# A change to a kernel

A Trainium2 kernel in raw Bass. Each change is traced through the code before it is run; then its result is given, and at the end why.

## The inputs

From the reference program:

~~~python
D_MODEL = 1024
BATCH = 1
SEQ = 1024
DEPTH = 2
DEC_BATCH = 1
DEC_SEQ = 64
PAST_LEN = 512
CHUNK = 64
HEAD_DIM = 64
SB_WIDTH = D_MODEL // 2
SB_HEADS = SB_WIDTH // HEAD_DIM
SGU_WIDTH = D_MODEL // 2
SGU_GROUPS = 8
SGU_GROUP_DIM = SGU_WIDTH // SGU_GROUPS
SGU_CHUNK = 128
QBLK = 128
IN_WIDTH = 3 * SB_WIDTH + 2 * SGU_WIDTH
MIX_WIDTH = SB_WIDTH + SGU_WIDTH
SSM_GROUP = 16
SSM_GROUPS = D_MODEL // SSM_GROUP
SSM_STATE = 64
STEP_MIN = 1e-3
STEP_MAX = 1e-1
_FFN_RAW = (8 * D_MODEL + 2) // 3
FFN_HIDDEN = ((_FFN_RAW + 255) // 256) * 256
N_AB = (DEPTH + 1) // 2
N_SSM = DEPTH // 2
RMS_EPS = 1e-6
kernel_name = 'stream_sb_gmlp_s5_step'
~~~

The reference program's inputs, by name, type and shape:

~~~text
x_prompt: float32 [1, 1024, 1024]
x_sample: float32 [1, 64, 1024]
cache_sb_k: float32 [1, 1, 512, 8, 64]
cache_sb_v: float32 [1, 1, 512, 8, 64]
state_ssm_re: float32 [1, 1, 64, 64]
state_ssm_im: float32 [1, 1, 64, 64]
norm_mix: float32 [2, 1024]
norm_ffn: float32 [2, 1024]
norm_final: float32 [1024]
ab_w_in: float32 [1, 1024, 2560]
sgu_w: float32 [1, 8, 128, 128]
sgu_b: float32 [1, 8, 128]
ab_w_out: float32 [1, 1024, 1024]
ssm_lam_re: float32 [1, 64, 64]
ssm_lam_im: float32 [1, 64, 64]
ssm_log_step: float32 [1, 64]
ssm_b_re: float32 [1, 64, 64, 16]
ssm_b_im: float32 [1, 64, 64, 16]
ssm_c_re: float32 [1, 64, 16, 64]
ssm_c_im: float32 [1, 64, 16, 64]
ssm_d: float32 [1, 1024]
ssm_w_glu: float32 [1, 1024, 2048]
ffn_w_gate: float32 [2, 1024, 2816]
ffn_w_up: float32 [2, 1024, 2816]
ffn_w_down: float32 [2, 2816, 1024]
~~~

## The kernel

This version passes the check below. Parts that the changes do not touch are left out, as marked.

~~~python
from contextlib import ExitStack
import concourse.bass as bass
from concourse import mybir
from concourse.alu_op_type import AluOpType as ALU
F32 = mybir.dt.float32
F32R = mybir.dt.float32r
ACT = mybir.ActivationFunctionType
P = 128
D = 1024
KD = D // P
SEQ, DEC = 1024, 64
T = SEQ + DEC
TILES = [(i * P, min(P, T - i * P)) for i in range((T + P - 1) // P)]
CHUNKS = [(0, 384), (384, 384), (768, 320)]
NC = len(CHUNKS)
# ... lines 16 to 20 left out
IN_TILES = 20
# ... lines 22 to 24 left out
TOKS = [("g", j) for j in range(4)] + [("k", j) for j in range(4)] + [("c", j) for j in range(4)] + [("v", j) for j in range(4)]
# ... lines 26 to 34 left out
L = 8
NCH = T // L
CW = (L + 1) * 16
GP = 32
# ... lines 39 to 44 left out
def slot(t):
# ... lines 46 to 48 left out
def build(nc, A, O):
    with ExitStack() as ctx:
        sems = {}
        def sem(name):
            if name not in sems:
                sems[name] = ctx.enter_context(nc.semaphore(name))
            return sems[name]
# ... lines 56 to 58 left out
        def plan(off, *specs):
            got = []
            for name, shape, dt in specs:
                n = 4
                for s in shape[1:]:
                    n *= s
                assert off + n <= SIZE, (name, off + n)
                got.append(nc.alloc_sbuf_tensor_at(name, shape, dt, offset=base + off))
                off += n
            return got + [off]
# ... lines 69 to 71 left out
        raw, off_w = plan(off, ("raw", [P, 2, D], F32))
        whi, wlo, off_h = plan(off_w, ("whi", [P, 6, D], F32R), ("wlo", [P, 6, D], F32R))
        hhi, hlo, off_x = plan(off_h, ("hhi", [P, KD * T], F32R), ("hlo", [P, KD * T], F32R))
        x, off_g = plan(off_x, ("x", [P, KD * T], F32))
        off_end = off_g + 8 * T * 4
        xin, nrow, _ = plan(off_g, ("xin", [P, 4, D], F32), ("nrow", [P, P], F32))
        zst0, mg, tri0, oa = plan(off_w + 4 * D * 4, ("zst0", [P, T], F32), ("mg", [P, 2, 384], F32), ("tri0", [P, P], F32))
        assert oa <= off_w + 6 * D * 4
        zst1, bT, oa = plan(off_w + 10 * D * 4, ("zst1", [P, T], F32), ("bT", [P, 4, P], F32))
        assert oa <= off_w + 12 * D * 4
        abuf, oa = plan(off_w + 8 * D * 4, ("abuf", [P, 8, 384], F32))
        assert oa <= off_w + 10 * D * 4 + T * 4
# ... lines 84 to 90 stand in the diff
        ug = [ug0, ug1]
        zlo, _ = plan(off_g + 8 * P * 4, ("zlo", [P, T], F32R))
        tokkv, oa = plan(off_a, ("tokkv", [P, 2, 9, P], F32))
        assert oa <= off_a + 3 * 3072
        KCOL = T + 64 + PAST
        kS, qS, vv, esp, tz, sphi, tri, comp, identr, dnegr, ost, oa = plan(
            off_x, ("kS", [P, 2, KCOL], F32R), ("qS", [P, 2, 2, 576], F32R), ("vv", [P, 13, P], F32), ("esp", [P, 4, 2, 512], F32),
            ("tz", [P, 4, 2, 512], F32), ("sphi", [P, 2, 2, 512], F32R), ("tri", [P, P], F32R), ("comp", [P, P], F32R),
            ("identr", [P, P], F32R), ("dnegr", [P, P], F32R), ("ost", [P, 576], F32))
        splo, _ = plan(off_x + 4 * (2 * KCOL + 4 * 576 + 13 * P), ("splo", [P, 4, 2, 512], F32R))
# ... lines 101 to 106 stand in the diff
        assert oa <= off_x
        kA1, qA1, oa = plan(off_h + KD * T * 4, ("kA1", [P, 2, 512], F32R), ("qA1", [P, 2, 2, 512], F32R))
        assert oa <= off_h + KD * T * 4 + 6 * 576 * 4
        hB, lB, xB, oa = plan(off_x, ("hB", [P, KD * 576], F32R), ("lB", [P, KD * 576], F32R), ("xB", [P, KD * 576], F32))
        hh, hl, xh = [hA, hB], [lA, lB], [xA, xB]
        eb, bo, co_, pb, _ = plan(off_x, ("eb", [P, 2, 8, NCH], F32), ("bo", [P, 8, 2, P], F32), ("co", [P, 8, 2, CW], F32),
                                  ("pb", [P, 2, GP, L], F32))
        zt, chi, clo, _ = plan(_, ("zt", [P, 512], F32), ("chi", [P, 512], F32R), ("clo", [P, 512], F32R))
        e32, _e = plan(off_x + 2 * 8 * NCH * 4, ("e32", [P, 2, GP, 32], F32))
        assert _ <= off_g
        ct, bb, pc, sc, ek, par, pp, off_t, = plan(
            off_g + 2 * T * 4, ("ct", [P, 2, GP, 16], F32), ("bb", [P, 2, GP, 16], F32), ("pc", [P, 2, GP, L + 1], F32),
            ("sc", [P, 20, GP], F32), ("ek", [P, 2, GP, 7], F32), ("par", [P, 5, GP], F32), ("pp", [P, 5, GP], F32))
        t1, t2, _ = plan(off_t, ("t1", [P, 8 * CW], F32), ("t2", [P, 8 * CW], F32))
        assert _ <= off_end
        lt, craw, lstep, _ = plan(off_t, ("lt", [P, 5, P], F32), ("craw", [P, 2, 8, 64], F32), ("lstep", [P, 2], F32))
        (S_step, S_mag, S_lrs, S_r8, S_sin, S_cos, S_ang, S_k, S_r, S_rc, S_a, S_b, S_c, S_nr, S_cor, S_coi, *S_ef) = (
            sc[:, n, :] for n in range(20))
        eb1, oa = plan(off_x + 2 * 8 * NCH * 4 + 8 * 2 * P * 4, ("eb1", [P, 2, 8, NCH], F32))
        S_e, S_f = S_ef[0:2], S_ef[2:4]
        o_rest = off_x + 2 * KD * 576 * 4 + KD * 576 * 4
        br0, br1, btp, kt, oa = plan(o_rest, ("br0", [P, 4, 2, P], F32), ("br1", [P, 4, 2, P], F32), ("btp", [P, 4, 2, P], F32),
                                     ("kt", [P, 8, P], F32))
        br = [br0, br1]
        hp0, oa = plan(o_rest, ("hp0", [P, KD * 512], F32))
        hp1, oa = plan(o_rest, ("hp1", [P, KD * 576], F32))
        hp = [hp0, hp1]
        zrow, _ = plan(off_h + 2 * KD * 512 * 4, ("zrow", [P, 512], F32))
        o_pad, o_mst = off_h + 2 * KD * 512 * 4, off_x - 2 * 576 * 4
        p4, carry, sfin, fin, rmo, own_mark, oa = plan(
            o_pad, ("p4", [P, 5, GP], F32), ("carry", [P, 2, GP], F32), ("sfin", [P, 2, GP], F32), ("fin", [P, 4, GP], F32),
            ("rmo", [P, 16], F32), ("own_mark", [P, 8], F32))
        assert oa <= o_pad + 2048
        cp, oa = plan(o_mst, ("cp", [P, 4, 2, CW], F32))
        zb, oa = plan(o_mst, ("zb", [P, 2, 576], F32))
        fout, oa = plan(o_mst, ("fout", [P, 4, P], F32))
        u, bt, tm, ca, sh, e3, yy, vw, r8 = ([] for _ in range(9))
        for h, (o, n) in enumerate(((off_h, 64), (off_x, 72))):
            *got, oa = plan(o, (f"u{h}", [P, 2, 8, n], F32), (f"bt{h}", [P, 4, 2, P], F32), (f"tm{h}", [P, 8, P], F32),
                            (f"ca{h}", [P, 4, 2, P], F32), (f"sh{h}", [P, 2, 4, n], F32), (f"e3{h}", [P, 2, 4, n], F32),
                            (f"yy{h}", [P, 2, 8, n], F32), (f"vw{h}", [P, 8 * n], F32),
                            (f"r8{h}", [P, 4 * n], F32))
            assert oa <= (o_pad, o_rest - KD * 576 * 4)[h]
            for kept, v in zip((u, bt, tm, ca, sh, e3, yy, vw, r8), got):
                kept.append(v)
        yf0, yo, oa = plan(off_h, ("yf0", [P, KD * 512], F32), ("yo", [P, 2, D], F32))
# ... lines 153 to 158 stand in the diff
        dE = nc.dram_tensor("dE", [P, 2, GP, NCH], F32).ap()
        dB = nc.dram_tensor("dB", [P, GP, 2, P], F32).ap()
        dC = nc.dram_tensor("dC", [P, GP, 2, CW], F32).ap()
        dP = nc.dram_tensor("dP", [P, 5, GP], F32).ap()
        dBT = nc.dram_tensor("dBT", [P, GP, 2, P], F32).ap()
        dT = nc.dram_tensor("dT", [P, 2 * GP, P], F32).ap()
        xs = nc.dram_tensor("xs", [P, KD * T], F32).ap()
# ... lines 166 to 183 left out
        def load_slab(sp, t, src, i=None, b=0):
# ... lines 185 to 190 left out
        def slab_hi(act, t, left=None, count=0, i=None, b=0, per=0):
# ... lines 192 to 194 left out
            act.activation(whi[:, slot(t), :], raw[:, t % 2, :], ACT.Copy).then_inc(sem("w_hi"), 1)
# ... lines 196 to 219 left out
        def pe_single(pe, t, c, ready=None):
# ... lines 221 to 228 left out
            eight(pe, acc(v), slot(t), c, ready).then_inc(sem("acc_ready"), 1)
        def square(act, c, f):
# ... lines 231 to 234 left out
            act.activation(abuf[:, e % 8, 0:n], x[:, f * T + s:f * T + s + n], ACT.Square).then_inc(sem("n_sq"), 1)
# ... lines 236 to 246 left out
        def norm_root(act, c):
# ... lines 248 to 251 left out
            act.activation(rms[:, c % 2, 0:n], ps[:, 5 + c, 0:n], ACT.Sqrt, bias=epsb[:, 0:1], scale=1.0 / D).then_inc(sem("n_rt"), 1)
        def norm_hi(act, c, f):
# ... lines 254 to 256 left out
            act.activation(hhi[:, f * T + s:f * T + s + n], fbuf[:, e % 4, 0:n], ACT.Copy).then_inc(sem("n_hi"), 1)
# ... lines 258 to 277 left out
        def kv_taken(m):
            return sum(TOK_READS[kind] for kind, _ in TOKS[:m])
        def tok_sent(m):
            return sum(TOK_OUT[TOKS[i][0]] for i in range(m % 2, m, 2))
        def tok_pe(pe, m):
            kind, j = TOKS[m]
            if m:
                pe.wait_ge(sem("kv_used"), kv_taken(m))
# ... lines 286 to 289 left out
            else:
                t = TOK_SLAB[m]
                pe.wait_ge(sem("acc_used"), in_done(t))
                if kind == "g" and j:
                    pe.wait_ge(sem("mix_take"), NC * j)
                elif kind == "k" and j == 0:
                    pe.wait_ge(sem("mix_take"), 4 * NC)
# ... lines 297 to 299 left out
        def tok_act(act, m):
            kind, j = TOKS[m]
            act.wait_ge(sem("kv_mm"), m + 1)
            if m >= 2:
                act.wait_ge(sem(f"tok_out{m % 2}"), tok_sent(m))
                if TOKS[m - 2][0] == "g":
                    act.wait_ge(sem("mix_mm"), NC * (TOKS[m - 2][1] + 1))
                elif TOKS[m - 2][0] == "c":
                    act.wait_ge(sem("c_lo"), TOKS[m - 2][1] + 1)
            if kind == "c":
                act.activation(tokkv[:, m % 2, 0:4, :], ps[:, 0, 0:512].rearrange("p (b n) -> p b n", b=4), ACT.Copy).then_inc(sem("kv_used"), 1)
                if j:
                    act.wait_ge(sem("c_out"), 32 * j)
                act.activation(chi[:], ps[:, 0, 0:512], ACT.Copy).then_inc(sem("kv_used"), 1)
                return
            f = GELU if kind == "g" else ACT.Copy
            for b, n in ((0, 3), (1, 3), (2, 2)):
                act.activation(tokkv[:, m % 2, 3 * b:3 * b + n, :], ps[:, b, 0:n * P].rearrange("p (b n) -> p b n", b=n), f
                               ).then_inc(sem("kv_used"), 1)
            act.activation(tokkv[0:DEC, m % 2, 8, :], ps[0:DEC, 2, 256:384], f).then_inc(sem("kv_used"), 1)
        def tok_store(sp, m):
# ... lines 321 to 325 left out
            sp.wait_ge(sem("kv_used"), kv_taken(m + 1))
# ... lines 327 to 332 left out
        def cache_pool(pool, m):
            j = TOKS[m][1]
            cs = slice(j * P, (j + 1) * P)
            pool.wait_ge(sem("kv_used"), kv_taken(m + 1))
# ... lines 337 to 350 left out
        def mix_pe(pe, j):
            pe.wait_ge(sem("kv_used"), kv_taken(j + 1))
# ... lines 353 to 368 left out
        def mix_pool(pool, j):
            for c in range(NC):
# ... lines 371 to 383 left out
                pool.dma_start(mT[(4 + j) * P:(5 + j) * P, s0:s0 + n], mg[:, s % 2, 0:n]).then_inc(sem(f"mix_sent{s % 2}"), 16)
        def xg_free(eng):
            for n in range(3):
                eng.wait_ge(sem(f"prep_out{n}"), stored(12, n))
            eng.wait_ge(sem("p_out"), 16)
# ... lines 389 to 394 stand in the diff
            eng.wait_ge(sem("z_lo"), 8)
            eng.wait_ge(sem("mix_sent0"), 16 * 6)
            eng.wait_ge(sem("mix_sent1"), 16 * 6)
            for b in range(2):
                eng.wait_ge(sem(f"tok_out{b}"), tok_sent(len(TOKS) + b))
        units = []
        for half in range(2):
            for pr in range(HEADS // 2):
                for q0, w, blocks in (((0, 512, range(3, -1, -1)),), ((512, 512, range(7, -1, -1)), (SEQ, DEC, range(4, -1, -1))))[half]:
                    blocks = list(blocks)
                    for b in blocks:
# ... lines 406 to 409 left out
                        else:
                            units.append(dict(pr=pr, q0=q0, off=0, w=w, kc=SEQ if b == 4 else T + 64 + b * P,
# ... lines 412 to 449 left out
        def kq_sample(eng, p):
            kq_rows(eng, p, [(kH, kL, SEQ, SEQ, DEC), (cH, cL, 0, T + 64, PAST)], [(SEQ, 512, DEC)], kS, qS, sem("ks_in"))
# ... lines 452 to 455 left out
        def kq_first(sp):
            kq_early(sp, 0)
# ... lines 458 to 515 left out
        def at_pool_make(pool):
            xg_free(pool)
            pool.memset(vv[:, 8, :], 0.0).then_inc(sem("pool"), 1)
            pool.memset(kS[:, :, T:T + 64].bitcast(F32), 0.0).then_inc(sem("pool"), 1)
# ... lines 520 to 534 left out
        def at_act(act, i):
# ... lines 536 to 539 left out
            if 1 <= i <= NU and units[i - 1]["last"]:
# ... lines 541 to 546 left out
                else:
# ... lines 548 to 552 left out
                    act.dma_start(mT[u["pr"] * P:(u["pr"] + 1) * P, u["q0"]:u["q0"] + m], ost[:, b:b + m]).then_inc(sem(f"o_stored{b // 512}"), 16)
# ... lines 554 to 602 left out
        def at_scores(pe, i):
# ... lines 604 to 608 left out
            late = u["half"] == 0 and u["pr"] % 2
# ... lines 610 to 654 left out
        G, USES, SRC, SLOTS = [], {"a": 0, "v": 0}, [], []
# ... lines 656 to 661 left out
        def group(kind, half, c, m, slabs, layer=0):
            who = "a" if kind in ("gate", "sig", "rms") else "v"
            s, n = HCH[half][c]
            G.append(dict(kind=kind, half=half, c=c, s=s, n=n, m=m, slabs=slabs, bank=len(G) % 3, who=who, no=USES[who],
                          slot=len(SLOTS), layer=layer))
# ... lines 667 to 676 left out
        def soon(slots, **kw):
            for k, v in kw.items():
                later.setdefault(len(SLOTS) - 1 + slots, []).append((k, v))
# ... lines 680 to 769 left out
        def after_slot(layer, half):
# ... lines 771 to 783 left out
            for k, h, at in list(stage["rms"]):
                if now >= at:
# ... lines 786 to 792 left out
                    end = norm_soon(k, h, 1, 4)
# ... lines 794 to 801 left out
        for kind, layer, half, n in sequence():
# ... lines 803 to 811 left out
            for b, gs in enumerate(make(layer, half, n)):
# ... lines 813 to 821 left out
                for h in range(2):
                    f = stage["f"][h]
                    if gate and n % 2 and f is not None and f < KD and len(SLOTS) >= stage["free"][h]:
                        F = 8 * h + f
                        work["sx"] = [F]
                        stage["f"][h], stage["free"][h] = f + 1, len(SLOTS) + 5
                new_slot(gs, **work)
                for F in work.get("sx", []):
                    soon(2, sc=[F])
# ... lines 831 to 844 stand in the diff
                    soon(end + 3, yg=[F])
                    if F % KD == KD - 1:
                        for i in range(2):
                            soon(8 + i, ys=list(range(KD * (F // KD) + 4 * i, KD * (F // KD) + 4 * i + 4)))
                        stage["glu"][F // KD] = len(SLOTS) + 8
                        if F // KD:
                            soon(11, fin=[0])
                            soon(12, fst=[0])
                after_slot(layer, half)
            if stage["mix"] is not None and 0 <= stage["mix"] < len(SLOTS):
                stage["mix"] = -1
                out_b()
                stage["rms"].append((1, 1, len(SLOTS)))
            if kind == "down" and n == PARTS - 1:
                if layer == 0:
                    stage["rms"].append((2, half, len(SLOTS) + 1))
                elif half == 0:
                    soon(2, os=[0])
                    for tt in range(4):
                        soon(4 + tt, ot=[tt])
                        soon(5 + tt, oo=[tt])
        new_slot(os=[1])
        for tt in range(4, 9):
# ... lines 868 to 873 stand in the diff
            rms_of[q] = g
        q_of = {g: q for q, g in rms_of.items()}
        for q, g in rms_of.items():
            assert (G[g]["half"], G[g]["c"]) == NORMS[q][1:]
        assert step_no[0] > NU
        last_group, last_slot, first_slot, first_group = {}, {}, {}, {}
        for g in range(NG):
            for t in G[g]["slabs"]:
                last_group[t], last_slot[t] = g, G[g]["slot"]
                first_slot.setdefault(t, G[g]["slot"])
                first_group.setdefault(t, g)
        t = IN_TILES + 2
        for n, S in enumerate(SLOTS):
            S["slabs"] = []
            if t < NSLAB and (t - 4 < IN_TILES or last_slot[t - 4] < n):
# ... lines 889 to 902 left out
        for layer, half in passes:
            seen = [g for g in range(NG) if G[g]["kind"] == "down" and (G[g]["layer"], G[g]["half"]) == (layer, half)]
            for n, g in enumerate(seen):
                m_part[g] = n // (KD * len(HCH[half]))
        def hid(g):
            return hid_no[(G[g]["layer"], G[g]["half"], G[g]["m"], G[g]["c"])]
        def ring(layer, half, n):
            return (FT * passes.index((layer, half)) + n) % 3
        def used(eng, g):
            eng.wait_ge(sem("use_" + G[g]["who"]), G[g]["no"] + 1)
        def product_kept(eng, h):
            g = seconds[h]
            if G[g]["kind"] == "up":
                eng.wait_ge(sem("hid_lo"), hid(g) + 1)
            else:
                eng.wait_ge(sem("glu_res"), lin_no[g] + 1)
# ... lines 919 to 952 stand in the diff
                        load_slab(sp, t + ahead, SRC[t + ahead - IN_TILES])
                for i in S["at"]:
                    at_loads(sp, i)
                for i in S["mi"]:
                    if i == 4:
                        sp.wait_ge(sem("u_pv"), NU)
                    mst_in(sp, i)
# ... lines 960 to 975 left out
                for F in S["st"]:
                    s5_load_y(sp, F)
                for tt in S["oo"]:
                    out_store(sp, tt)
# ... lines 980 to 988 stand in the diff
                    else:
# ... lines 990 to 996 stand in the diff
                if S["at"] and other_table:
                    nc.scalar.preload_act_table_set("natural_log_exp_and_others")
# ... lines 999 to 1003 left out
                for F in S["sv"]:
# ... lines 1005 to 1009 left out
                for g in S["groups"]:
                    other_table = other_table or G[g]["kind"] in ("gate", "rms")
                    if G[g]["kind"] in ("gate", "sig"):
# ... lines 1013 to 1024 left out
                for e, g, q in S["sq"]:
# ... lines 1026 to 1034 left out
                    else:
# ... lines 1036 to 1038 left out
                        out = nsq[:, a % 2, 0:n]
                    o = cols_of(half, f, G[g]["s"], n)
# ... lines 1041 to 1049 left out
                        act.activation(hh[half][:, cols_of(half, f, s, n)], nf[:, u_ % 2, 0:n], ACT.Copy).then_inc(sem("m_hi"), 1)
                for h in S["os"]:
                    out_root(act, h)
# ... lines 1053 to 1061 stand in the diff
                    half, cs, src = mst_cut(i)
                    pool.wait_ge(sem("ms_hi"), i + 1)
                    pool.tensor_tensor(hl[half][:, cs], src, hh[half][:, cs].bitcast(F32), ALU.subtract).then_inc(sem("ms_lo"), 1)
# ... lines 1065 to 1069 left out
                for g in S["groups"]:
                    if G[g]["kind"] == "up":
                        n, half = G[g]["n"], G[g]["half"]
                        b = ring(G[g]["layer"], half, G[g]["m"])
                        o = G[g]["s"] - HALF[half][0]
# ... lines 1075 to 1077 left out
                for e, g, q in S["sq"]:
                    n = G[g]["n"]
                    if SQ[e][1]:
# ... lines 1081 to 1084 left out
                        pool.tensor_tensor(msum[:, q % 2, 0:n], msum[:, q % 2, 0:n], nsq[:, a % 2, 0:n], ALU.add).then_inc(sem("m_add"), 1)
# ... lines 1086 to 1093 left out
        def evict_dve(dve, g):
# ... lines 1095 to 1112 left out
            elif v["who"] == "v":
                dve.wait_ge(sem("g_ready"), g + 1)
                if kind == "outS" or kind == "outB":
# ... lines 1116 to 1123 stand in the diff
                    cut1 = cut2 = 0
                for i in at[:-1]:
                    at_dve_t(dve, i)
# ... lines 1127 to 1191 left out
            k, half, c = NORMS[q]
            if k == 3 or q == 6:
                act.wait_ge(sem("s_sh"), KD * (2 if k == 3 and half else 1))
# ... lines 1195 to 1206 stand in the diff
            if g >= 3:
                used(pe, g - 3)
            out = ps[:, v["bank"], 0:n]
# ... lines 1210 to 1222 left out
            for j in range(count):
# ... lines 1224 to 1251 left out
                mm = three(pe, out, slot(t), col, r1, r2, j == 0, j == count - 1)
            mm.then_inc(sem("g_ready"), 1)
# ... lines 1254 to 1262 stand in the diff
                for i in at[-1:]:
                    at_pe(pe, i)
                side = side_pe(pe, S)
                for n, g in enumerate(gs):
# ... lines 1267 to 1276 left out
                for _ in side:
# ... lines 1278 to 1328 left out
        def pre_dve(dve, f):
            dve.wait_ge(sem("s_K"), f + 1)
            if f:
                dve.wait_ge(sem("t_out"), 16 * L * f)
# ... lines 1333 to 1344 left out
        def pre_done(eng):
            eng.wait_ge(sem("bt_out"), 16 * KD)
            eng.wait_ge(sem("t_out"), 16 * L * KD)
# ... lines 1348 to 1354 left out
        def s5_load(sp, F):
# ... lines 1356 to 1358 left out
            if f == 0:
                sp.wait_ge(sem("g_ready"), max(g for g in ups if (G[g]["layer"], G[g]["half"]) == (0, h)) + 1)
# ... lines 1361 to 1383 left out
        def s5_x_pe(pe, F):
            h, f = divmod(F, KD)
            nn = NN[h]
            pe.wait_ge(sem("bt_in"), 16 * (F + 1))
            pe.wait_ge(sem(f"u_in{F % 2}"), 16 * L * (F // 2 + 1))
            if F:
                pe.wait_ge(sem("s_sh"), F)
            else:
                pe.wait_ge(sem("e_BT"), 2 * KD)
            for q in range(2):
                for j in range(4):
                    o = (4 * q + j) * nn if h == 0 else j * nn
                    for a in range(2):
                        mm = pe.matmul(ps[64 * a:64 * a + 64, 3 + (q if h else 0), o:o + nn],
# ... lines 1398 to 1403 stand in the diff
            pe.wait_ge(sem("tm_in"), 16 * (F + 1))
            pe.wait_ge(sem("ca_in"), 16 * (F + 1))
            pe.wait_ge(sem("s_sh"), F + 1)
            if F:
                pe.wait_ge(sem("e_Y"), 2 * F)
            else:
                pe.wait_ge(sem("e_K"), 2 * KD)
            for j in range(4):
                out = [ps[:, 5 + a, j * nn:(j + 1) * nn] for a in range(2)]
                for a in range(2):
                    pe.matmul(out[a], tm[h][:, 2 * j + a, :], u[h][:, F % 2, 2 * j + a, :], start=True, stop=False)
                for q in range(2):
# ... lines 1416 to 1422 stand in the diff
            act.wait_ge(sem("s_Y"), F + 1)
            if F >= 2:
                act.wait_ge(sem(f"y_stored{F % 2}"), 16 * L * (F // 2))
# ... lines 1426 to 1428 left out
        def s5_y_sp(sp, F):
# ... lines 1430 to 1432 left out
            for t in range(L):
                sp.dma_start(dY[h][f * P:(f + 1) * P, t * nn:(t + 1) * nn].rearrange("(g c) n -> c g n", c=16),
                              yy[h][16 * t:16 * t + 16, F % 2, :, :]).then_inc(sem(f"y_stored{F % 2}"), 16)
        def s5_z_sp(sp, F):
            h, f = divmod(F, KD)
            sp.wait_ge(sem(f"y_stored{F % 2}"), 16 * L * (F // 2 + 1))
# ... lines 1439 to 1449 left out
        def own(dve, ins):
            ins.then_inc(sem("sd"), 1)
            chain[1] += 1
            dve.wait_ge(sem("sd"), chain[1])
# ... lines 1454 to 1530 left out
        def fin_dve(dve):
            dve.wait_ge(sem("fin_mm"), 1)
            dve.wait_ge(sem("y_f"), 2 * KD)
            dve.tensor_copy(fout[0:GP].rearrange("p q n -> p (q n)"), ps[0:GP, 3, :]).then_inc(sem("fin_t"), 1)
        def fin_store(sp):
            sp.wait_ge(sem("fin_t"), 1)
            for q, o in enumerate(("re_p", "im_p", "re_s", "im_s")):
                sp.dma_start(O[o].rearrange("o b g p -> (o b g p)").rearrange("(j q) -> j q", q=P), fout[0:GP, q, :]).then_inc(sem("fin_out"), 16)
# ... lines 1539 to 1544 left out
        def split_act(act, i):
            h, f = divmod(i, KD)
            w = HALF[h][1]
            if f == 0:
                act.wait_ge(sem("s_Y"), KD * (h + 1))
                for b in range(2):
                    act.wait_ge(sem(f"y_stored{b}"), 16 * L * 4 * (h + 1))
# ... lines 1552 to 1579 left out
        def out_root(act, h):
            act.wait_ge(sem("y_sum"), h + 1)
            for n, q in out_rows(h):
                act.activation(rmo[0:n, q], ps[0:n, 3, q], ACT.Sqrt, bias=epsb[0:n, 0:1], scale=1.0 / D).then_inc(sem("y_root"), 1)
# ... lines 1584 to 1615 left out
        def prep_sp(sp):
            for j, (src, n) in enumerate((("ssm_lam_re", 1), ("ssm_lam_im", 2), ("state_ssm_re", 3), ("state_ssm_im", 4))):
                v = A[src].rearrange("o g p -> (o g p)" if src[0:3] == "ssm" else "o b g p -> (o b g p)")
                sp.dma_start(lt[0:GP, n, :], v.rearrange("(j q) -> j q", q=P)).then_inc(sem("par_loaded"), 16)
            sp.dma_start(lstep[0:GP, :], A["ssm_log_step"].rearrange("o (j a) -> (o j) a", a=2)).then_inc(sem("step_loaded"), 16)
# ... lines 1621 to 1631 left out
        def prep_pe_first(pe):
# ... lines 1633 to 1635 left out
            pe.wait_ge(sem("tables"), 1)
# ... lines 1637 to 1646 left out
        def prep_pe_second(pe):
            pe.wait_ge(sem("tables"), 4)
            craw_pe(pe, 3)
            pe.wait_ge(sem("ws_loaded"), 16)
            pe.wait_ge(sem("tables"), 8)
# ... lines 1652 to 1654 left out
        def prep_dve_in(dve):
            dve.wait_ge(sem("step_loaded"), 16)
            dve.tensor_copy(lt[0:GP, 0, :].rearrange("j (a p) -> j a p", a=2), lstep[0:GP, :].unsqueeze(2).to_broadcast([GP, 2, 64])
                            ).then_inc(sem("tables"), 1)
            dve.wait_ge(sem("prep_mm"), 2)
            dve.tensor_copy(par[:], ps[:, 3, 0:5 * GP].rearrange("p (n j) -> p n j", n=5)).then_inc(sem("tables"), 1)
            for q in range(4):
                dve.wait_ge(sem("prep_mm"), 3 + q)
                v = ps[0:64, q % 3, :].rearrange("p (j a c) -> p j a c", a=2, c=16)
                for a in range(2):
                    dve.tensor_scalar(ct[64 * a:64 * a + 64, q // 2, 16 * (q % 2):16 * (q % 2) + 16, :], v[:, :, a, :],
                                      (1.0, -1.0)[q // 2], None, ALU.mult).then_inc(sem("tables"), 1)
            dve.wait_ge(sem("prep_mm"), 7)
            dve.wait_ge(sem("tri0_made"), 1)
            for g in range(8):
                dve.tensor_tensor(wsT[:, g, :], ps[:, 1 + g // 4, (g % 4) * P:(g % 4 + 1) * P], tri0[:], ALU.mult).then_inc(sem("tables"), 1)
        def prep_act_scalars(act, part):
            if part == 0:
                act.wait_ge(sem("tables"), 2)
                act.activation(S_step, par[:, 0, :], ACT.Exp).then_inc(sem("pa"), 1)
            elif part == 1:
                act.wait_ge(sem("pd_exp"), 1)
                act.activation(S_mag, S_lrs, ACT.Exp).then_inc(sem("pa"), 1)
                act.activation(S_r8, S_lrs, ACT.Exp, scale=float(L)).then_inc(sem("pa"), 1)
# ... lines 1679 to 1682 left out
        def prep_dve_scalars(dve):
            def own(ins):
                ins.then_inc(sem("pd"), 1)
                chain[0] += 1
                dve.wait_ge(sem("pd"), chain[0])
# ... lines 1688 to 1696 left out
            dve.wait_ge(sem("tables"), 2)
# ... lines 1698 to 1770 left out
            def own(ins):
                ins.then_inc(sem("pd"), 1)
                chain[0] += 1
                dve.wait_ge(sem("pd"), chain[0])
# ... lines 1775 to 1810 left out
        def prep_dve_block(dve, n):
            kind, blk = BLOCKS[n]
            j0 = 8 * blk
            own, free = prep_own(dve)
            def cross(o, p_, b_, v1, v2, op0, op1):
# ... lines 1816 to 1818 left out
                free(dve.tensor_tensor(v1, p_[0], b_[1], ALU.mult))
                own(dve.tensor_tensor(v2, p_[1], b_[0], ALU.mult))
                return dve.tensor_tensor(o[1], v1, v2, op1)
            if kind == 0:
# ... lines 1823 to 1825 left out
                sh = [P, 8, 4, 32]
                p_ = [e32[:, r, j0:j0 + 8, :].unsqueeze(2).to_broadcast(sh) for r in range(2)]
                b_ = [g4[:, r, j0:j0 + 8, :].unsqueeze(3).to_broadcast(sh) for r in range(2)]
                o_ = [to[:, r, :, 0:P].rearrange("p j (q k) -> p j q k", k=32) for r in range(2)]
                v1, v2 = (t[:, 0:8 * P].rearrange("p (j q k) -> p j q k", q=4, k=32) for t in (t1, t2))
                own(cross(o_, p_, b_, v1, v2, ALU.subtract, ALU.add))
                free(dve.tensor_copy(to[:, 0, :, P:NCH], to[:, 0, :, 0:NCH - P]))
                dve.tensor_copy(to[:, 1, :, P:NCH], to[:, 1, :, 0:NCH - P]).then_inc(sem("prep_made"), 1)
            elif kind == 1:
# ... lines 1835 to 1841 stand in the diff
                cross(o_, p_, b_, v1, v2, ALU.subtract, ALU.add).then_inc(sem("prep_made"), 1)
            else:
# ... lines 1844 to 1850 stand in the diff
                cross(o_, p_, c_, v1, v2, ALU.add, ALU.subtract).then_inc(sem("prep_made"), 1)
            dve.wait_ge(sem("prep_made"), n + 1)
        def prep_pool_block(pool, n):
            kind, blk = BLOCKS[n]
            js = slice(8 * blk, 8 * blk + 8)
# ... lines 1856 to 1862 stand in the diff
            act.wait_ge(sem("acc_ready"), v + 1)
            if KIND[t] == "u":
# ... lines 1865 to 1874 left out
        def _(sp):
            for tt, (s, n) in enumerate(TILES):
# ... lines 1877 to 1880 left out
                if tt == 3:
                    for j, w in enumerate((A["norm_mix"][0], A["norm_mix"][1], A["norm_ffn"][0], A["norm_ffn"][1],
# ... lines 1883 to 1889 left out
            sp.wait_ge(sem("n_f"), KD * NC)
            sp.dma_start(xs, x[:]).then_inc(sem("x_out"), 16)
# ... lines 1892 to 1904 stand in the diff
            sp.wait_ge(sem("fin_out"), 16 * 4)
        @block.gpsimd
        def _(pool):
# ... lines 1908 to 1922 left out
            def store(t):
# ... lines 1924 to 1929 left out
                else:
                    pool.wait_ge(sem("mix_f"), 4 * NC)
                pool.tensor_tensor(zlo[:], zst[ZS[t] % 2][:], zhi[:].bitcast(F32), ALU.subtract).then_inc(sem("z_lo"), 1)
# ... lines 1933 to 1943 stand in the diff
                    store(t)
                if t == 7:
                    pool.wait_ge(sem("pp_made"), 1)
# ... lines 1947 to 1952 stand in the diff
        def _(act):
            def take(tt):
# ... lines 1955 to 1995 left out
            for t in range(2, IN_TILES):
# ... lines 1997 to 2000 left out
                if kind != "u" and z >= 2:
# ... lines 2002 to 2004 left out
                    if KIND[u] in "kq":
                        act.wait_ge(sem("z_lo"), sum(KIND[i] in "kq" for i in range(u + 1)))
                if kind == "u" and t >= 4:
                    act.wait_ge(sem("mix_f"), NC * (t // 2 - 1))
# ... lines 2009 to 2014 left out
                if kind in "kq":
                    n = sum(KIND[i] in "kq" for i in range(t))
                    act.wait_ge(sem("acc_used"), NC * (t + 1))
                    if n:
                        act.wait_ge(sem("z_stored"), 32 * n)
                    else:
                        act.wait_ge(sem("mix_f"), 4 * NC)
# ... lines 2022 to 2025 left out
        def _(dve):
# ... lines 2027 to 2054 left out
        def _(pe):
# ... lines 2056 to 2085 left out
            pe.wait_ge(sem("tables"), 18)
# ... lines 2087 to 2116 left out
~~~

## The check

Each version is built for the chip and then run in the instruction-level simulator with its race detector on. The run must end, and the outputs must be finite and agree with the reference within bounds. A version can fail by a data race, a semaphore race, a deadlock, NaN or inf, wrong values, a read of memory that it has not written, or a refusal by the build. The simulator fills memory that was never written with NaN and refuses most reads of bytes that still belong to an earlier tile.

## Change 1, to the kernel above

~~~diff
--- before.py
+++ after.py
@@ -84,7 +84,6 @@
         zst = [zst0, zst1]
         ug0, _ = plan(off_end, ("ug0", [P, T], F32))
         wsr, _ = plan(off_w + 3 * D * 4, ("wsr", [P, 8, P], F32))
-        g4, _ = plan(off_end + T * 4, ("g4", [P, 2, GP, 4], F32))
         zhi, _ = plan(off_end, ("zhi", [P, T], F32R))
         wsT, ug1, oa = plan(off_g, ("wsT", [P, 8, P], F32), ("ug1", [P, T], F32))
         assert oa <= off_g + 2 * T * 4
@@ -101,6 +100,7 @@
         ab2, fb2, oa = plan(off_a, ("ab2", [P, 2, 512], F32), ("fb2", [P, 2, 512], F32))
         nf, nsq, oa = plan(off_w + 4 * D * 4, ("nf", [P, 2, 512], F32), ("nsq", [P, 2, 512], F32))
         msum, mrm, oa = plan(off_w + 10 * D * 4, ("msum", [P, 2, 512], F32), ("mrm", [P, 512], F32))
+        ms3, oa = plan(off_w + 10 * D * 4 + 3 * 512 * 4, ("ms3", [P, 512], F32))
         hA, lA, _, rh, rl, xA, mst, oa = plan(
             off_h, ("hA", [P, KD * 512], F32R), ("lA", [P, KD * 512], F32R), ("hpad", [P, 512], F32), ("rh", [P, 3, 576], F32R),
             ("rl", [P, 3, 576], F32R), ("xA", [P, KD * 512], F32), ("mst", [P, 2, 576], F32))
@@ -153,6 +153,9 @@
         yf1, oa = plan(off_x, ("yf1", [P, KD * 576], F32))
         yf = [yf0, yf1]
         ps = ctx.enter_context(nc.psum_tensor("ps", [P, 8, 512], F32))
+        g4 = ps[:, 3, 256:512].rearrange("p (r j k) -> p r j k", r=2, k=4)
+        pbs = ps[:, 3, 0:2 * 8 * L].rearrange("p (r j k) -> p r j k", r=2, k=L)
+        pcs = ps[:, 3, 256:256 + 2 * 8 * (L + 1)].rearrange("p (r j k) -> p r j k", r=2, k=L + 1)
         kH, kL, qH, qL = (nc.dram_tensor(n, [SB, T], F32).ap() for n in ("kH", "kL", "qH", "qL"))
         cH, cL = (nc.dram_tensor(n, [SB, PAST], F32).ap() for n in ("cH", "cL"))
         mT = nc.dram_tensor("mT", [D, T], F32).ap()
@@ -389,6 +392,11 @@
             eng.wait_ge(sem("z_stored"), 32 * 8)
             eng.wait_ge(sem("c_out"), 32 * 4)
             eng.wait_ge(sem("mix_f"), 4 * NC)
+        def products_done(eng):
+            eng.wait_ge(sem("acc_ready"), NC * IN_TILES)
+            eng.wait_ge(sem("z_lo"), 8)
+            eng.wait_ge(sem("mix_sent0"), 16 * 6)
+            eng.wait_ge(sem("mix_sent1"), 16 * 6)
         def front_done(eng):
             eng.wait_ge(sem("acc_ready"), NC * IN_TILES)
             eng.wait_ge(sem("acc_used"), NC * IN_TILES)
@@ -831,14 +839,11 @@
                     soon(3, sd=[F])
                     if F % KD < KD - 1:
                         soon(4, sl=[F + 1])
+                    soon(5, sy=[F])
+                    soon(6, sv=[F])
                     if F % KD < KD - 1:
-                        soon(6, sy=[F])
-                        soon(7, sv=[F], st=[F + 1])
-                        end = 8
-                    else:
-                        soon(5, sy=[F])
-                        soon(6, sv=[F])
-                        end = 6
+                        soon(6, st=[F + 1])
+                    end = 6 if F % KD == KD - 1 else 7
                     soon(end, so=[F])
                     soon(end + 1, sz=[F])
                     soon(end + 2, sg=[F])
@@ -868,6 +873,7 @@
             new_slot(ot=[tt], oo=[tt])
         assert not later and not stage["rms"] and stage["glu"] == [-1, -1], (later, stage)
         NG = len(G)
+        FIRST_DENSE = G[0]["slot"]
         NSLAB = IN_TILES + len(SRC)
         rms_of = {NORMS.index((k, h, c)): None for k, h, c in NORMS if k < 4}
         for q, g in zip([q for q in sorted(rms_of, key=lambda q: q)], [g for g in range(NG) if G[g]["kind"] == "rms"]):
@@ -919,34 +925,38 @@
         def cols_of(half, k, s, n):
             o = k * HALF[half][1] + s - HALF[half][0]
             return slice(o, o + n)
+        def mst_at(i):
+            return {2: nsq[:, 1, :], 3: ms3}.get(i, mst[:, i % 2, :])
         def mst_in(sp, i):
             half, tile = (0, 4 + i) if i < 4 else (1, i % 8)
             s, n = HALF[half]
-            if i >= 2:
+            if i >= 4:
                 sp.wait_ge(sem("ms_lo"), i - 1)
+            if i == 2:
+                sp.wait_ge(sem("tables"), 18)
             if half and tile < 4:
                 for b in range(2):
                     sp.wait_ge(sem(f"o_stored{b}"), 16 * 4)
-            sp.dma_start(mst[:, i % 2, 0:n], mT[tile * P:(tile + 1) * P, s:s + n]).then_inc(sem(f"ms_in{i % 2}"), 16)
+            sp.dma_start(mst_at(i)[:, 0:n], mT[tile * P:(tile + 1) * P, s:s + n]).then_inc(sem(f"ms_in{i if i < 4 else i % 2}"), 16)
         def mst_cut(i):
             half, tile = (0, 4 + i) if i < 4 else (1, i % 8)
             n = HALF[half][1]
-            return half, slice(tile * n, (tile + 1) * n), mst[:, i % 2, 0:n]
+            return half, slice(tile * n, (tile + 1) * n), mst_at(i)[:, 0:n]
         xs3 = xs.rearrange("p (f t) -> p f t", f=KD)
         x_half = [xh[h][:].rearrange("p (f t) -> p f t", f=KD) for h in range(2)]
         def x_load(sp, half):
             s, n = HALF[half]
             sp.dma_start(x_half[half], xs3[:, :, s:s + n]).then_inc(sem(f"x_in{half}"), 16)
         def mid_sp(sp, ahead):
-            front_done(sp)
+            products_done(sp)
+            for i in range(4):
+                mst_in(sp, i)
+            sp.wait_ge(sem("tok_out0"), tok_sent(14))
             v_early(sp, 0)
             kq_early(sp, 1)
-            mst_in(sp, 0)
-            mst_in(sp, 1)
             x_load(sp, 0)
+            front_done(sp)
             v_early(sp, 1)
-            mst_in(sp, 2)
-            mst_in(sp, 3)
             for S in SLOTS:
                 for t in S["slabs"]:
                     if t + ahead < NSLAB:
@@ -980,9 +990,11 @@
                 for _ in S["fst"]:
                     fin_store(sp)
         def mid_act(act):
-            front_done(act)
+            products_done(act)
             other_table = True
-            for S in SLOTS:
+            for no, S in enumerate(SLOTS):
+                if no == FIRST_DENSE:
+                    front_done(act)
                 for t in S["slabs"]:
                     if t - 4 < IN_TILES:
                         slab_hi(act, t, "acc_ready", NC * (t - 3))
@@ -990,7 +1002,7 @@
                         slab_hi(act, t, "g_ready", last_group[t - 4] + 1)
                 for i in S["ms"]:
                     half, cs, src = mst_cut(i)
-                    act.wait_ge(sem(f"ms_in{i % 2}"), 16 * (i // 2 + 1))
+                    act.wait_ge(sem(f"ms_in{i if i < 4 else i % 2}"), 16 if i < 4 else 16 * (i // 2))
                     if i == 4:
                         act.wait_ge(sem("u_pv"), NU)
                     act.activation(hh[half][:, cs], src, ACT.Copy).then_inc(sem("ms_hi"), 1)
@@ -1053,9 +1065,11 @@
                 for tt in S["ot"]:
                     out_take(act, tt, 1)
         def mid_pool(pool):
-            front_done(pool)
+            products_done(pool)
             pre_zero(pool)
-            for S in SLOTS:
+            for no, S in enumerate(SLOTS):
+                if no == FIRST_DENSE:
+                    front_done(pool)
                 for t in S["slabs"]:
                     slab_lo(pool, t)
                 for i in S["ms"]:
@@ -1116,8 +1130,10 @@
                     dve.wait_ge(sem(f"x_in{half}"), 16)
                 dve.tensor_tensor(xo, out, xo, ALU.add).then_inc(sem("use_v"), 1)
         def mid_dve(dve):
-            front_done(dve)
-            for S in SLOTS:
+            products_done(dve)
+            for no, S in enumerate(SLOTS):
+                if no == FIRST_DENSE:
+                    front_done(dve)
                 gs, at = S["groups"], S["at"]
                 cut1, cut2 = len(gs) // 4, len(gs) // 2
                 if not at or len(gs) < 4:
@@ -1195,12 +1211,10 @@
         def side_pe(pe, S):
             for f in S["pre"]:
                 yield from pre_pe(pe, f)
+            for F in S["sx"]:
+                yield from s5_x_pe(pe, F)
             for F in S["sy"]:
-                s5_y_pe(pe, F)
-            for F in S["sx"]:
-                s5_x_pe(pe, F)
-            if S["sy"] or S["sx"]:
-                yield
+                yield from s5_y_pe(pe, F)
         def dense_pe(pe, g, halfway=None):
             v = G[g]
             kind, half, m, n, s = v["kind"], v["half"], v["m"], v["n"], v["s"]
@@ -1254,9 +1268,10 @@
         def mid_pe(pe):
             pe.wait_ge(sem("at_made"), 4)
             pe.wait_ge(sem("acc_used"), NC * IN_TILES)
-            pe.wait_ge(sem("kv_used"), kv_taken(len(TOKS)))
-            for S in SLOTS:
+            for no, S in enumerate(SLOTS):
                 gs, at = S["groups"], S["at"]
+                if no == FIRST_DENSE:
+                    pe.wait_ge(sem("kv_used"), kv_taken(len(TOKS)))
                 for i in at[:-1]:
                     at_pe(pe, i)
                     at_pe_rest(pe, i)
@@ -1398,6 +1413,7 @@
                                        bt[h][:, j, q, 64 * a:64 * a + 64], u[h][:, F % 2, 2 * j + a, :], start=True, stop=True,
                                        skip_group_check=True)
             mm.then_inc(sem("s_X"), 1)
+            yield
         def s5_y_pe(pe, F):
             h, f = divmod(F, KD)
             nn = NN[h]
@@ -1416,7 +1432,10 @@
                     for a in range(2):
                         r = slice(64 * a, 64 * a + 64)
                         mm = pe.matmul(out[a], ca[h][r, j, q, :], sh[h][r, q, j, :], start=False, stop=q == 1)
+                if j == 1:
+                    yield
             mm.then_inc(sem("s_Y"), 1)
+            yield
         def s5_y_act(act, F):
             h, f = divmod(F, KD)
             nn = NN[h]
@@ -1835,7 +1854,8 @@
                 if stored(n, 1):
                     dve.wait_ge(sem("prep_out1"), stored(n, 1))
                 sh = [P, 8, L, 16]
-                p_ = [pb[:, r, j0:j0 + 8, :].unsqueeze(3).to_broadcast(sh) for r in range(2)]
+                own(dve.tensor_copy(pbs, pb[:, :, j0:j0 + 8, :]))
+                p_ = [pbs[:, r].unsqueeze(3).to_broadcast(sh) for r in range(2)]
                 b_ = [bb[:, r, j0:j0 + 8, :].unsqueeze(2).to_broadcast(sh) for r in range(2)]
                 o_ = [bo[:, :, r, :].rearrange("p j (s c) -> p j s c", c=16) for r in range(2)]
                 v1, v2 = (t[:, 0:8 * P].rearrange("p (j s c) -> p j s c", s=L, c=16) for t in (t1, t2))
@@ -1844,7 +1864,8 @@
                 if stored(n, 2):
                     dve.wait_ge(sem("prep_out2"), stored(n, 2))
                 sh = [P, 8, L + 1, 16]
-                p_ = [pc[:, r, j0:j0 + 8, :].unsqueeze(3).to_broadcast(sh) for r in range(2)]
+                own(dve.tensor_copy(pcs, pc[:, :, j0:j0 + 8, :]))
+                p_ = [pcs[:, r].unsqueeze(3).to_broadcast(sh) for r in range(2)]
                 c_ = [ct[:, r, j0:j0 + 8, :].unsqueeze(2).to_broadcast(sh) for r in range(2)]
                 o_ = [co_[:, :, r, :].rearrange("p j (s c) -> p j s c", c=16) for r in range(2)]
                 v1, v2 = (t[:, 0:8 * CW].rearrange("p (j s c) -> p j s c", s=L + 1, c=16) for t in (t1, t2))
@@ -1856,7 +1877,7 @@
             pool.wait_ge(sem("prep_made"), n + 1)
             dst, src = ((dE[:, :, js, :], (eb, eb1)[blk % 2]), (dB[:, js, :, :], bo), (dC[:, js, :, :], co_))[kind]
             pool.dma_start(dst, src[:]).then_inc(sem(f"prep_out{PLACE[n]}"), 16)
-        PREP_AT = [12, 13, 14, 14, 15, 15, 16, 16, 17, 18, 19, 19]
+        PREP_AT = [(9, 0), (10, 0), (11, 0), (11, 1), (12, 1), (13, 0), (13, 1), (14, 0), (14, 1), (15, 0), (16, 0), (17, 0)]
         def in_evict(act, t, c):
             s, n = CHUNKS[c]
             v, z = IN_NO[(t, c)], ZS[t]
@@ -1892,13 +1913,13 @@
             for t in range(4, IN_TILES + 5):
                 if t < IN_TILES + 4:
                     load_slab(sp, t, in_slab(t) if t < IN_TILES else SRC[t - IN_TILES])
+                if t == IN_TILES + 2:
+                    xg_free(sp)
+                    kq_first(sp)
                 if t - 4 in TOK_AT:
                     tok_store(sp, TOK_AT.index(t - 4))
                 if t == 15 or 17 <= t < 20:
                     cache_load(sp, max(0, t - 16))
-                if t == IN_TILES + 2:
-                    xg_free(sp)
-                    kq_first(sp)
             mid_sp(sp, 2)
             sp.wait_ge(sem("y_out0"), 16 * 5)
             sp.wait_ge(sem("y_out1"), 16 * 4)
@@ -1933,11 +1954,13 @@
                 pool.dma_start(hi[j * P:(j + 1) * P, :], zhi[:].bitcast(F32)).then_inc(sem("z_stored"), 16)
                 pool.wait_ge(sem("z_lo"), n + 1)
                 pool.dma_start(lo[j * P:(j + 1) * P, :], zlo[:].bitcast(F32)).then_inc(sem("z_stored"), 16)
+            def prep_stores(t, late):
+                for n in range(12):
+                    if PREP_AT[n] == (t, late):
+                        prep_pool_block(pool, n)
             for t in range(IN_TILES):
                 slab_lo(pool, t + 2)
-                for n in range(12):
-                    if PREP_AT[n] == t:
-                        prep_pool_block(pool, n)
+                prep_stores(t, 0)
                 if 2 <= t <= 8 and t % 2 == 0:
                     mix_pool(pool, t // 2 - 1)
                 if KIND[t] in "kq":
@@ -1947,6 +1970,7 @@
                     pool.dma_start(dP, pp[:]).then_inc(sem("p_out"), 16)
                 if t in TOK_AT and TOKS[TOK_AT.index(t)][0] == "c":
                     cache_pool(pool, TOK_AT.index(t))
+                prep_stores(t, 1)
             at_pool_make(pool)
             mid_pool(pool)
         @block.scalar
~~~

### Trace

1. Hunks in order.
- `g4` leaves SBUF.
- `ms3` is added, 2048 bytes at `off_w + 10*D*4 + 6144`.
- `g4`, `pbs`, `pcs` become views of PSUM bank 3, columns 256:512, 0:128 and 256:400.
- `products_done` is a shorter `front_done`.
- S5 scheduling: `sy`, `sv`, `st` and `so` each come one slot earlier when F is not the last of a half.
- `FIRST_DENSE` is added.
- `mst_at`/`mst_in`/`mst_cut`: four buffers and `ms_in0..3`.
- `mid_sp` is reordered; act, pool and dve wait `products_done`, then `front_done` at the first dense slot; PE delays its `kv_used` wait.
- `side_pe` runs x before y, with yields.
- Kinds 1 and 2 copy `pb`/`pc` to PSUM.
- `PREP_AT` holds tuples; Pool stores move earlier.
- SP runs `xg_free`, `kq_first` before the token store at t = 22.

2. Shapes of the PSUM views. `g4`: 256 = 2·32·4. `pbs`: 2·8·8 = 128. `pcs`: 2·8·9 = 144, ending at 400. All are fp32 in one 2 KiB bank. `own(dve.tensor_copy(pbs, pb[:, :, j0:j0 + 8, :]))` has [P,2,8,8] on both sides, and `pc` gives [P,2,8,9]. VectorE may write 4-byte dtypes to PSUM.

3. Does any VectorE instruction get two PSUM tensor inputs, the second of which the chip, by the PSUM page, would read as zeros? Kind 0 multiplies `e32` (SBUF) by `g4`; kind 1 `pbs` by `bb` (SBUF); kind 2 `pcs` by `ct` (SBUF). v1 and v2 are slices of `t1`, `t2`, in SBUF. The printed uses have one each. The instructions that fill `g4` are in left-out lines; a product of two `g4` slices there would be wrong, but no printed line shows one.

4. Do `pcs` bytes destroy `g4` while a kind 0 block still needs it? `BLOCKS` is left out. The plan constrains it: `e32` starts at `off_x + 2*8*NCH*4`, exactly where `bo` starts, and `eb1` starts where `co` starts. A kind 1 block before the last kind 0 block would already destroy `e32`. So kind 0 comes first, and `g4` is dead when `pcs` is written.

5. Who else touches bank 3? `par` is read from `ps[:, 3, 0:160]` by DVE itself at the second `tables` step, before scalars. The raw C transposes are read from `q % 3`, banks 0 to 2. `wsT` reads banks 1 and 2. Token products use 0 to 2, norms 5 to 7. Mix results appear to share the token banks: `tok_pe` waits `mix_take` before its g and k products. The body of `acc(v)` is left out; it shares the stage with the bank 3 `par` transposes. Attention starts on PE after `at_made`, whose producers lie partly in unseen lines; Pool's part follows `xg_free`, which needs every `prep_out` and so every `prep_made`. DVE's bank 3 reads are over by then.

6. Same-engine hazards of the copies: `own` waits `pd` after the copy, so the multiply reads landed data. The next block's copy follows `dve.wait_ge(sem("prep_made"), n + 1)` on the last instruction of the previous block, so its reads are done.

7. `mst_in` bytes. Relative to `off_w + 4*D*4`: `nsq[:, 1, :]` is 6144..8192; `zst0` ends at 4352, `mg` at 7424, `tri0` at 7936. So it overlaps `mg` slot 1 and `tri0`. `mg` is closed by `mix_sent1 >= 96`: 12 mix chunks, six per slot. `tri0` is closed by `tables >= 18`: 1+1+8+8 = 18, the last being the eighth `wsT` product. Relative to `off_w + 10*D*4`: `ms3` is 6144..8192, `bT` is 4352..6400, an overlap of 256 bytes. `bT` serves the mixes, all sent before this load; its reader is in left-out lines. `msum`+`mrm` end at 6144, clear.

8. Loads 0 and 1 go to `mst`, the last 4608 bytes before `off_x`: 16384·3+2048+13824+4608 = 69632 = 2·8·1088·4. That is old `hlo`, read by PE only until `acc_ready >= 60`. Their source rows 4..7 of `mT` are covered by `mix_sent`.

9. Counts on `ms_in`. i = 0..3 each wait 16 on their own semaphore. i = 4: wait 32 on `ms_in0`, increments from 0 and 4. i = 5: 32 on `ms_in1`. i = 6: 48, from 0, 4, 6. i = 11: 80, from 1, 5, 7, 9, 11. Load 4 waits `ms_lo >= 3`, so tile 0 is consumed; load 6 waits 5, so tile 4 is. Later ACT writes to `nsq` follow dense groups whose operands include tile 2's split; the exact PE wait is left out.

10. `sp.wait_ge(sem("tok_out0"), tok_sent(14))` covers m = 0,2,..,12. Could m = 14's store fill the count? `tok_act(14)` waits the same value before evicting, and `tok_store(14)` waits for that eviction. So m = 14 is issued only after the count was full. m = 12 is ("v", 0), the one pair 0 needs; pair 1 waits for `front_done`.

11. `kq_early(sp, 1)` and `x_load(sp, 0)` write `kA1`, `qA1`, `xA`, all in old `hhi`/`hlo`, free after `acc_ready`. The z stores were awaited in `xg_free`.

12. Can `xg_free` before the store for tile 18 deadlock? It needs `z_stored` 256, `c_out`, `prep_out`, `p_out`, `mix_f`. Slabs up to 22 are already requested, so tile 19 can run. `TOK_AT` is left out; cache loads at t = 15, 17, 18, 19 put the four c products ahead, and SP's loop ends at t - 4 = 20, which fits v at 17..20. Then the held store is m = 13, awaited by `tok_act(15)`, after tile 19. No cycle closes.

13. Pool stores earlier: block 0 at t = 9, after `pp_made` at t = 7. The four `cache_pool` calls keep their order among themselves. Whether DVE or ACT stages sit beyond what slab 11 feeds is unseen. DVE's own use of `PREP_AT`, if any, is left out.

14. Delayed `kv_used` on PE: the token evictions read banks 0..2, dense groups write `len(G) % 3`, also 0..2, and the wait stands before the first dense slot. Attention runs beside dense groups, so it must use other banks. `ab2`/`fb2` alias `tokkv`; they are dense-slot temporaries as far as printed, and `front_done` precedes them.

15. S5: x(F+1) before y(F) writes bank 3/4, while y uses 5/6. Both wait `s_sh >= F+1`, from `sd` at slot +3. y(F) needs `tm_in`, loaded through `st[F]` at the previous base +6, at most this base +1; y is at +5. The yield after `j == 1` falls between complete column groups, so a dense matmul in banks 0..2 disturbs no open sum. `for _ in side` drains the remainder.

16. Weighing: no printed line yields a fault. The riskiest new access is the load of tile 6 into `nsq[:, 1, :]` over `mg` and `tri0`, closed by `mix_sent1` and `sp.wait_ge(sem("tables"), 18)`. Remaining risk lies in the unseen `g4` writers, `acc(v)` banks and the token order at `xg_free`. The forecast is a pass.

Verdict before the run: it passes the check (chance of passing: 73 in 100).

### Result

The version passed the check. It also gave the right result on a Trainium2 chip.

## Why change 1 passed

A near version failed with a semaphore race:

~~~text
SemaphoreRace: Activation (I-3978) waits for semaphore $134 ms_in0 >= 16, which can be met by SP (I-311) (incremented it to 16) and also by SP (I-314) (incremented it to 32): on hardware the wait may pass after either.
~~~

From that version to this one:

~~~diff
--- before.py
+++ after.py
@@ -938,5 +938,5 @@
                 for b in range(2):
                     sp.wait_ge(sem(f"o_stored{b}"), 16 * 4)
-            sp.dma_start(mst_at(i)[:, 0:n], mT[tile * P:(tile + 1) * P, s:s + n]).then_inc(sem(f"ms_in{i % 2}"), 16)
+            sp.dma_start(mst_at(i)[:, 0:n], mT[tile * P:(tile + 1) * P, s:s + n]).then_inc(sem(f"ms_in{i if i < 4 else i % 2}"), 16)
         def mst_cut(i):
             half, tile = (0, 4 + i) if i < 4 else (1, i % 8)
@@ -1003,5 +1003,5 @@
                 for i in S["ms"]:
                     half, cs, src = mst_cut(i)
-                    act.wait_ge(sem(f"ms_in{i % 2}"), 16 * (i // 2 + 1))
+                    act.wait_ge(sem(f"ms_in{i if i < 4 else i % 2}"), 16 if i < 4 else 16 * (i // 2))
                     if i == 4:
                         act.wait_ge(sem("u_pv"), NU)
~~~

The easiest place to break is the prefetch of the four first mix tiles. Before the change, load 2 stood behind `sp.wait_ge(sem("ms_lo"), i - 1)`, so tile 0 had been waited for and split before `ms_in0` could rise again. The change starts that wait at `if i >= 4:`, and loads 0 and 2 are now in flight together, into `mst` and `nsq[:, 1, :]`.

In the near version both incremented `ms_in0`. The message shows it: the wait for 16 can be met by I-311, which brings the count to 16, or I-314, which brings it to 32. The first two loads that SP issues on `ms_in0` are loads 0 and 2. The deciding rule is the DMA page's: two DMAs in flight on one semaphore can fill each other's count, so 16 need not mean that tile 0 has landed.

Here `ms_in{i if i < 4 else i % 2}` gives tiles 0 to 3 a semaphore each, waited at 16. From load 4 on, `ms_in0` and `ms_in1` are reused, but load 4 needs `ms_lo >= 3` and load 5 needs 4, so the earlier waits on them are past. The count `16 * (i // 2)` fits: tile 4 waits 32, from loads 0 and 4; tile 11 waits 80, from 1, 5, 7, 9 and 11.

The new destination of load 2 overlaps `mg` and `tri0`, closed by `mix_sent1` and `tables >= 18`.

The trace in hindsight. The forecast was right. Step 9 decided it: one semaphore per early tile, recounted as 32, 48 and 80, with loads 4 and 6 held by `ms_lo`. It did not say that sharing `ms_in0` between loads 0 and 2 would be the race. Steps 3, 5, 7, 9, 12, 13 and 14 rested partly on left-out lines: the `g4` writers, the banks of `acc(v)`, the reader of `bT`, the dense waits, `TOK_AT`, the DVE stages and the attention banks; the place of the v products in step 12 was a guess. Step 4 concluded more than it showed: the overlap of `e32` with `bo` rules out only a kind 1 block before the last kind 0 block. It is a kind 2 block that writes `pcs` over `g4`, and its place rests on the left-out `BLOCKS`. The result settles these for this version: no wrong operand, bank conflict or deadlock arose, and the chip gave the right result.

To carry over. When a change drops a consumer wait to let more DMA loads fly at once, check that no wait can be met by the increments of a load now in flight that it did not count, and recount every later wait on the reused ones.
